# A change to a kernel

A Trainium2 kernel in Tile. Each change is traced through the code before it is run; then its result is given, and at the end why.

## The inputs

From the reference program:

~~~python
D_MODEL = 1024
BATCH = 1
SEQ = 1024
DEPTH = 1
CHUNK = 64
Q_BLOCK = 128
MIX_WIDTH = D_MODEL
GLA_WIDTH = MIX_WIDTH // 2
DSA_WIDTH = MIX_WIDTH - GLA_WIDTH
GLA_HEADS = 4
GLA_DV = GLA_WIDTH // GLA_HEADS
GLA_DK = GLA_DV // 2
GLA_QK = GLA_HEADS * GLA_DK
GLA_LOWRANK = 16
GLA_TAU = 16.0
DSA_HEADS = 8
DSA_DH = DSA_WIDTH // DSA_HEADS
IDX_HEADS = 8
IDX_DIM = 64
TOPK_MAX = 256
D_FF = 2816
LN_EPS = 1e-5
RMS_EPS = 1e-6
DEEPNORM_ALPHA = (2.0 * DEPTH) ** 0.25
DEEPNORM_BETA = (8.0 * DEPTH) ** -0.25
IN_SPLITS = (GLA_QK, GLA_QK, GLA_WIDTH, GLA_WIDTH, GLA_LOWRANK,
             DSA_WIDTH, DSA_WIDTH, DSA_WIDTH, IDX_HEADS * IDX_DIM, IDX_DIM, IDX_HEADS)
IN_TOTAL = 2 * GLA_QK + 2 * GLA_WIDTH + GLA_LOWRANK + 3 * DSA_WIDTH + IDX_HEADS * IDX_DIM + IDX_DIM + IDX_HEADS
kernel_name = "hymba_gla_dsa_macaron_deepnorm"
_drawn_inputs = setup_inputs
def setup_inputs(seed: int = 0) -> dict:
    key = jax.random.key(seed)
    ks = jax.random.split(key, 17)
    nrm = lambda k, shape, fan_in, gain=1.0: jax.random.normal(k, shape, jnp.float32) * (gain * fan_in ** -0.5)
    return {
        "x": jax.random.normal(ks[0], (BATCH, SEQ, D_MODEL), jnp.float32),
        "w_in": nrm(ks[1], (DEPTH, D_MODEL, IN_TOTAL), D_MODEL),
        "w_gla_a2": nrm(ks[2], (DEPTH, GLA_LOWRANK, GLA_QK), GLA_LOWRANK),
        "b_gla_a": 0.1 * jax.random.normal(ks[3], (DEPTH, GLA_QK), jnp.float32),
        "gla_norm_g": 1.0 + 0.02 * jax.random.normal(ks[4], (DEPTH, GLA_DV), jnp.float32),
        "w_out": nrm(ks[5], (DEPTH, MIX_WIDTH, D_MODEL), MIX_WIDTH, DEEPNORM_BETA),
        "ffn1_w_gu": nrm(ks[6], (DEPTH, D_MODEL, 2 * D_FF), D_MODEL),
        "ffn1_w_down": nrm(ks[7], (DEPTH, D_FF, D_MODEL), D_FF, DEEPNORM_BETA),
        "ffn2_w_gu": nrm(ks[8], (DEPTH, D_MODEL, 2 * D_FF), D_MODEL),
        "ffn2_w_down": nrm(ks[9], (DEPTH, D_FF, D_MODEL), D_FF, DEEPNORM_BETA),
        "ln1_g": 1.0 + 0.02 * jax.random.normal(ks[10], (DEPTH, D_MODEL), jnp.float32),
        "ln1_b": 0.02 * jax.random.normal(ks[11], (DEPTH, D_MODEL), jnp.float32),
        "ln2_g": 1.0 + 0.02 * jax.random.normal(ks[12], (DEPTH, D_MODEL), jnp.float32),
        "ln2_b": 0.02 * jax.random.normal(ks[13], (DEPTH, D_MODEL), jnp.float32),
        "ln3_g": 1.0 + 0.02 * jax.random.normal(ks[14], (DEPTH, D_MODEL), jnp.float32),
        "ln3_b": 0.02 * jax.random.normal(ks[15], (DEPTH, D_MODEL), jnp.float32),
    }
def setup_inputs(seed=0):
    import zlib
    import numpy as np
    out = dict(_drawn_inputs(seed))
    spreads = {}
    factors = {'b_gla_a': 6.666,
     'gla_norm_g': 24.136,
     'ln2_g': 2.863,
     'ln2_b': 2.716,
     'ln3_g': 8.246,
     'ln3_b': 8.229}
    for name, (base, spread) in spreads.items():
        noise = np.random.default_rng([zlib.crc32(name.encode()), seed]).standard_normal(out[name].shape)
        drawn = base * np.exp(spread * noise) if base else spread * noise
        out[name] = __import__('jax').numpy.asarray(drawn.astype(out[name].dtype))
    for name, factor in factors.items():
        out[name] = (out[name] * factor).astype(out[name].dtype)
    return out
~~~

## The kernel

This version passes the check below. Parts that the changes do not touch are left out, as marked.

~~~python
from contextlib import ExitStack, contextmanager
import concourse.bass as bass
import concourse.tile as tile
from concourse import mybir
from concourse.masks import make_identity
F32 = mybir.dt.float32
F32R = mybir.dt.float32r
BF16 = mybir.dt.bfloat16
F16 = mybir.dt.float16
I32 = mybir.dt.int32
U8 = mybir.dt.uint8
AF = mybir.ActivationFunctionType
# ... lines 13 to 15 left out
P = 128
T = 1024
D = 1024
KD = D // P
FF = 2816
NF = FF // P
NB = T // P
# ... lines 23 to 54 left out
        raw = self.raw(f"raw{i}")
# ... lines 56 to 72 left out
        return pool.tile([P, 1024], F32, tag="raw", name=name, bufs=2)
    def pair(self, name):
        return [
            self.pool.tile([P, 1024], F32R, tag=t, name=f"{t}{name}", bufs=RING) for t in ("whi", "wlo")
# ... lines 77 to 81 left out
def v_cols(t):
    return t.rearrange("p (k f) -> p k f", k=KD)
# ... lines 84 to 89 left out
class Block:
    def __init__(self, ctx, tc, aps):
# ... lines 92 to 100 left out
        self.wpool = E(tc.tile_pool(name="wpool", bufs=1))
        self.ps_pj = E(tc.tile_pool(name="ps_pj", bufs=2, space=PSUM))
# ... lines 103 to 110 left out
        self.fill = []
# ... lines 112 to 114 left out
    def in_order(self, *engines):
        body = self.nc.cur_bb.bb.instructions
        last = body[-1]
        yield
        body = self.nc.cur_bb.bb.instructions
        start = next(k for k in reversed(range(len(body))) if body[k] is last) + 1
# ... lines 121 to 132 left out
    def any_order(self):
        last = self.nc.cur_bb.bb.instructions[-1]
        yield
        body = self.nc.cur_bb.bb.instructions
        start = next(k for k in reversed(range(len(body))) if body[k] is last) + 1
        self.loose.update(i.name for i in body[start:])
    def uid(self, s):
        self._ntile += 1
        return f"{s}_{self._ntile}"
    def new_half(self, slot, names=("xh", "xl"), shape=(P, KD, HT), dt=F32R):
# ... lines 143 to 145 left out
    def new_xT(self, slots=(0, 1)):
        halves = [self.new_half(i) for i in slots]
        return [[h[j] for h in halves] for j in range(2)]
    def split_T(self, src, b, xT, k0=0, k1=KD):
# ... lines 150 to 195 left out
    def two_sums(self, hl, first, second):
        for i, name in enumerate((first, second)):
            self.sums[name] = [t[:, 4 * i : 4 * i + 4, :] for t in hl]
    def turn_in(self, src, j, name):
        pt = self.ps_tp.tile([P, 4, P], F32, tag="tp", name=self.uid("tp"))
# ... lines 201 to 203 left out
    def feed(self, b, t):
        names = ("12", "22") if b >= NB // 2 else ("11", "21")
        for i, name in enumerate(names):
# ... lines 207 to 214 left out
    def plain_weights(self, r):
        out = {}
        for k, t in enumerate(r, 1):
# ... lines 218 to 222 left out
    def quad_weights(self, r, out):
        G = self.nc.gpsimd
        a11, a21, a12, a22 = [t[:, :, f * P : (f + 1) * P] for t in r for f in range(2)]
        for srcs in ((("A11", a11), ("A12", a12)), (("A22", a22),)):
            hl = [t.rearrange("p (s k f) -> p s k f", s=2, k=4) for t in self.w.pair(self.uid("q"))]
            for i, (name, src) in enumerate(srcs):
# ... lines 229 to 234 left out
        yield
        for names, t in ((("S4", "S1"), r[1]), (("S2", "S3"), r[0])):
            hl = [q.rearrange("p (k f) -> p k f", k=4) for q in self.w.pair(self.uid("q"))]
            for i, name in enumerate(names):
                out[name] = [q[:, :, i * P : (i + 1) * P] for q in hl]
            self.w.split(hl, t)
    def product(self, bank, left, right, start=True, stop=True):
# ... lines 242 to 244 left out
        for k in range(4):
# ... lines 246 to 249 left out
            while self.fill and self.fill[0][0] <= self.step:
                self.fill.pop(0)[1]()
# ... lines 252 to 255 left out
    def c_tile(self, cp, name):
        i = self.made_c % sum(n for _, n in cp)
# ... lines 258 to 260 left out
    def quad(self, a, weights, ps, cp):
# ... lines 262 to 267 left out
        def tile(name):
            return self.c_tile(cp, name)
# ... lines 270 to 273 left out
        yield
        for _ in weights:
            pass
# ... lines 277 to 287 left out
        yield c11, c12, c21, c22
    def gate_up(self, w_gu, first, fills, ps, cp, h_dram, w_down, t_dram):
        nc = self.nc
        V = nc.vector
        def fill(items):
            assert not self.fill
            self.step = 0
            self.fill = list(items)
        def quad(g, i):
            a = {}
            w = self.quad_weights(self.quad_raw(w_gu, i * FF + 2 * g * P), a)
            next(w)
            return self.quad(a, w, ps, cp)
        def store(g, h, spare):
# ... lines 302 to 308 left out
            for m, (name, _) in enumerate(self.DOWN):
# ... lines 310 to 312 left out
        fill(fills[0])
        h = {}
        for c in "12":
            for i, a in enumerate(first):
                banks = [self.bank(ps) for _ in range(2)]
# ... lines 318 to 326 left out
        fill(fills[1])
        begun = quad(1, 0)
        next(begun)
        assert not self.fill
        yield
        store(0, [h[f, c] for f in range(2) for c in "12"], [self.c_tile(cp, "s") for _ in range(3)])
# ... lines 333 to 360 left out
    def down(self, w_down, h_dram, t_dram, ps, load, after_block, after_all=None, ordered=None):
# ... lines 362 to 384 left out
        def add(bank, r, m, i):
# ... lines 386 to 388 left out
            for n, (left, right) in enumerate(((lh, wh), (lh, wl), (ll, wh))):
# ... lines 390 to 394 left out
        def stat(b, c):
            if b not in stats:
                stats[b] = self.small.tile([P, 2, 6], F32, tag="stats", name=self.uid("st"), bufs=NB)
# ... lines 398 to 441 left out
        for m, (name, _) in enumerate(self.DOWN):
            pools = ((self.ps_tp, "tp"), (self.ps_pj, "pj")) if m % 2 else ((ps, "z"), (ps, "y"))
            out = [pool.tile([P, 512], F32, tag=t, name=self.uid("pd"), bufs=2) for pool, t in pools for _ in range(2)]
# ... lines 445 to 467 left out
    def mixer_units(self, w_in, w_out):
# ... lines 469 to 481 left out
        def gla_units(p):
            u["gq", p] = add(v_cols, [(whole, cols(C_GQ + p * P))])
            u["gk", p] = add(v_cols, [(whole, cols(C_GK + p * P))])
# ... lines 485 to 527 left out
    def proj_feat(self, u, i, xT, m=P):
        return list(self.proj_steps(u, i, xT, m))[-1]
    def proj_steps(self, u, i, xT, m=P):
        nc = self.nc
        xh, xl = xT[0][i], xT[1][i]
        wh, wl = self.w.get(u)
        pt = self.ps_pj.tile([P, 512], F32, tag="pj", name=self.uid("pf"))
        for k in range(KD):
            nc.tensor.matmul(pt[:m], wh[:, k, :m], xh[:, k, :], start=(k == 0), stop=False)
            nc.tensor.matmul(pt[:m], wh[:, k, :m], xl[:, k, :], start=False, stop=False)
            nc.tensor.matmul(pt[:m], wl[:, k, :m], xh[:, k, :], start=False, stop=(k == KD - 1))
            yield pt
    def proj_tok(self, u, b, xT):
        return list(self.tok_steps(u, b, xT))[-1]
    def tok_steps(self, u, b, xT):
        nc = self.nc
        cols = slice((b % 4) * P, (b % 4) * P + P)
        xh, xl = xT[0][b // 4], xT[1][b // 4]
        pt = self.ps_pj.tile([P, 512], F32, tag="pj", name=self.uid("pt"))
        for k in range(KD):
            wh, wl = self.w.get(u + k // 2)
            nc.tensor.matmul(pt, xh[:, k, cols], wh[:, k % 2, :], start=(k == 0), stop=False)
            nc.tensor.matmul(pt, xh[:, k, cols], wl[:, k % 2, :], start=False, stop=False)
            nc.tensor.matmul(pt, xl[:, k, cols], wh[:, k % 2, :], start=False, stop=(k == KD - 1))
            yield pt
    def index_parts(self, u, xT, ip, mT, between, later):
# ... lines 554 to 558 left out
        for i in range(2):
# ... lines 560 to 569 left out
            next(between, None)
            for t in range(4):
# ... lines 572 to 578 left out
                next(between, None)
            for _ in between:
                pass
            if i == 0:
                yield
                between = later.pop()((ik_hi, ik_lo, iq))
        yield ik_hi, ik_lo, iq
# ... lines 586 to 594 left out
    def index_scores(self, b, parts, wI, ip, sp, ps, scores):
# ... lines 596 to 600 left out
        for c0 in range(0, n, w):
            for h in range(8):
# ... lines 603 to 614 left out
                if h == 3:
                    yield
            yield
        nc.gpsimd.memset(sc[0:64, n - 64 : n], NEG)
    def search_keys(self, scores, keep, sp, tp):
# ... lines 620 to 627 left out
        for gi, grp in enumerate(((2, 3, 4, 5), (6,), (7,))):
            s = {"blocks": grp, "act": gi >= 1, "id": gi, "n": (grp[-1] + 1) * P}
            t = keep.tile([P, 3, len(grp)], I32, name=f"search{gi}")
            s.update((k, t[:, j, :]) for j, k in enumerate(("ge", "thr", "cnt")))
            state.append(s)
        def count(s, value):
            count = s["cnt"].bitcast(F32)
            for j, b in enumerate(s["blocks"]):
# ... lines 636 to 662 left out
        for s in state:
            for j, b in enumerate(s["blocks"]):
# ... lines 665 to 674 left out
        above = self.small.tile([P, 1], F32, tag="mx", name=self.uid("above"))
# ... lines 676 to 724 left out
    def gla_pair(self, p, g, gp, go, sgp, ps, masks, consts, o_dram):
# ... lines 726 to 729 left out
        az = [gp.tile([P, HT], F32, tag="ee", name=self.uid("az"), bufs=2) for _ in range(2)]
# ... lines 731 to 757 left out
        yield
        gq, gk, gv, gg = g[p]
        states = [None]
        ebl = gp.tile([P, NB], F32, tag="ebl", name=self.uid("ebl"), bufs=2)
        nc.scalar.activation(ebl, bT.rearrange("p (b t) -> p b t", t=P)[:, :, P - 1], AF.Exp, scale=1.0 / 16)
        def turned_keys(i):
# ... lines 764 to 772 left out
            nc.gpsimd.tensor_mul(ke, gk[:, ts], el)
# ... lines 774 to 780 left out
        def states_of(i, kt):
            last = NB - 1 - 4 * i
            pkv = self.ps_tp.tile([P, 4, P], F32, tag="tp", name=self.uid("pkv"))
            for j in range(min(4, last)):
                for h in range(2):
                    rows = slice(h * 64, h * 64 + 64)
                    nc.tensor.matmul(
                        pkv[rows, j, :], kt[:, j, rows], gv[:, 4 * i + j, h * P : (h + 1) * P], start=True, stop=True
# ... lines 789 to 798 left out
        for i in range(2):
            ts = slice(i * HT, (i + 1) * HT)
            if not p:
                kt = turned_keys(i)
                yield
                states_of(i, kt)
                yield
            at = go.tile([P, 4, 2, P], F32, tag="at", name=self.uid("at"), bufs=1)
            for step, L in enumerate((0, 64, 32, 16, 8, 4, 2, 1)):
                if p and L == 4:
                    kt = turned_keys(i)
                if L == 8:
                    eb = gp.tile([P, HT], F32, tag="ee", name=self.uid("eb"), bufs=2)
                    nc.scalar.activation(eb, bT[:, ts], AF.Exp, scale=1.0 / 16)
                    V.tensor_mul(qe[0][:HP], gq[:HP, ts], eb[:HP])
                    nc.gpsimd.tensor_mul(qe[1][HP:], gq[HP:, ts], eb[HP:])
                if L == 0:
                    qk = kz[1]
                    nc.gpsimd.tensor_mul(qk, gk[:, ts], gq[:, ts])
# ... lines 818 to 827 left out
                    yield
# ... lines 829 to 837 left out
                kv, qv, ev, zv = [
                    t.rearrange("p (n s l) -> p n s l", s=2, l=L) for t in (gk[:, ts], gq[:, ts], ee, kk)
# ... lines 840 to 865 left out
                yield
            if p == 1 and i == 1:
                po = [self.ps_pj.tile([P, 4, P], F32, tag="pj", name=self.uid("po")) for _ in range(2)]
            else:
                po = [t.tile([P, 4, P], F32, tag="ps", name=self.uid("po")) for t in ps]
            for j in range(4):
                b = 4 * i + j
                tk = slice(j * P, (j + 1) * P)
                for h in range(2):
                    vcols = slice(h * P, (h + 1) * P)
                    nc.tensor.matmul(po[h][:, j, :], at[:, j, h, :], gv[:, b, vcols], start=True, stop=(b == 0))
# ... lines 877 to 879 left out
                if j % 2:
                    yield
            for h in range(2):
                ss = go.tile([P, 4], F32, tag="ss", name=self.uid("ss"), bufs=2)
                og = sgp.tile([P, 4, P], F32, tag=f"og{h}", name=self.uid("og"))
                sq = go.tile([P, P], BF16, tag="sq", name=self.uid("sq"), bufs=1)
# ... lines 886 to 888 left out
                rs = go.tile([P, 4], F32, tag="grs", name=self.uid("grs"), bufs=2)
                self.rsqrt(rs, ss, 4)
                for j in range(4):
                    V.scalar_tensor_tensor(
# ... lines 893 to 895 left out
                        gg[:, 4 * i + j, h * P : (h + 1) * P],
# ... lines 897 to 903 left out
                yield
# ... lines 905 to 916 left out
    def attend(self, kst, vt, bias, q_dram, qp, ep, tp, rp, ps, begin, end):
# ... lines 918 to 920 left out
        def logits(x):
            if x >= 8 * NB:
# ... lines 923 to 932 left out
            pl = ps.tile([P, 2, 512], F32, tag="lg", name=self.uid("lg"), bufs=2)
# ... lines 934 to 972 left out
                out[b] = self.ps_pj.tile([P, 4, P], F32, tag="pj", name=self.uid("pv"))
# ... lines 974 to 996 left out
        with self.in_order():
            for x in range(3):
                logits(x)
            for p in range(4 * NB):
                b, q = divmod(p, 4)
                if q == 0:
                    cat = begin(b)
                    if b + 1 < NB and b + 1 not in self.q_tiles:
# ... lines 1005 to 1014 left out
    def run(self):
# ... lines 1016 to 1022 left out
        q_dram, k_dram = [
            [[self.dram.tile([512, HT], F32, name=f"{t}_{s}{i}") for s in ("hi", "lo")] for i in range(2)]
# ... lines 1025 to 1027 left out
        with tc.tile_pool(name="masks", bufs=1, reuse_waits="tile") as mkp:
# ... lines 1029 to 1036 left out
        firsts, seconds = range(NB // 2), range(NB // 2, NB)
        def front(n, first, blocks, held, left, ps, early, fed):
# ... lines 1039 to 1041 left out
            def turned(j, name):
                src = {"T1": (j, 0), "T3": (j + 4, 0), "T2": (j + 4, 1), "T4": (j, 1)}
                src.update({"21": (j, 1), "12": (j + 4, 0), "22": (j + 4, 1)})
                def item():
# ... lines 1046 to 1050 left out
                    if (j, name) == (0, "T1"):
                        held.pop().close()
                        pool = left.enter_context(tc.tile_pool(name=f"t1_{n}", bufs=1, reuse_waits="tile"))
                        self.sums["T1"] = [pool.tile([P, 4, HT], F32R, name=f"t1{p}_{n}") for p in ("h", "l")]
# ... lines 1055 to 1059 left out
            def spread(at, gap, items):
                return [(at + int(gap * i), turned(*item)) for i, item in enumerate(items)]
# ... lines 1062 to 1076 left out
            next(work)
            return work
        def back(n, ps, src, norm, after_block, *more):
            kept, st = ExitStack(), ExitStack()
            pools = {
                t: x.enter_context(tc.tile_pool(name=f"{t}{n}", bufs=1, side="right", reuse_waits="tile"))
# ... lines 1083 to 1085 left out
            def load():
                acc = [pools["acc_a" if b < 4 else "acc_b"].tile([P, D], F32, name=f"acc{n}_{b}") for b in range(NB)]
                for b in range(NB):
                    nc.sync.dma_start(acc[b], src[b * P : (b + 1) * P, :])
                ln.extend(self.bcast_row(pools["ln"], a[f"{norm}_{t}"], f"{t}_bc") for t in ("g", "b"))
                return acc, [pools["u"].tile([P, HT], F32, name=f"u{n}_{r}") for r in range(4)]
# ... lines 1092 to 1096 left out
        def two_pools(name):
            held, tiles = [], {}
            for which, bs in (("first", firsts), ("second", seconds)):
                held.append(ExitStack())
                pool = held[-1].enter_context(tc.tile_pool(name=f"{name}_{which}", bufs=1, side="right", reuse_waits="tile"))
                tiles.update((b, pool.tile([P, D], F32, name=f"{name}{b}")) for b in bs)
            return held, tiles
        def half_pair(pool, name):
            return [pool.tile([P, KD, HT], F32R, name=f"{name}{p}") for p in ("h", "l")]
# ... lines 1106 to 1114 left out
        with ExitStack() as st:
            xp = st.enter_context(tc.tile_pool(name="sums1", bufs=1, reuse_waits="tile"))
            for names in (("11", "21"), ("22", "12"), ("T2", "T3")):
                self.two_sums(half_pair(xp, f"b{names[0]}_"), *names)
# ... lines 1119 to 1134 left out
            for _ in work:
                pass
        xp_stack = ExitStack()
        self.xpool = xp_stack.enter_context(tc.tile_pool(name="xpool", bufs=1, reuse_waits="tile"))
        x1T = self.new_xT()
# ... lines 1140 to 1143 left out
        rest, kept = back(1, ps_ff, x[0], "ln1", norm1, lambda b, k, acc: self.split_T(acc[b], b, x1T, k, k + 4), ordered)
        ff_stack.close()
        cat_stack = ExitStack()
        with ExitStack() as s2:
# ... lines 1148 to 1151 left out
            nc.gpsimd.memset(one, 1.0)
            for b in range(TOPK // P):
                nc.gpsimd.memset(bias[b], 0.0)
                nc.gpsimd.memset(bias[b][0:64, b * P + 64 : (b + 1) * P], DROP)
            with ExitStack() as s3:
                mp = s3.enter_context(tc.tile_pool(name="mix", bufs=1, reuse_waits="tile"))
                ps = [
                    s3.enter_context(tc.tile_pool(name=f"ps_mix{i}", bufs=2, space=PSUM, reuse_waits="tile"))
                    for i in range(2)
                ]
                mT = mp.tile([P, T], F32, name="mT")
                wa2 = mp.tile([P, 256], F32, name="wa2")
                nc.sync.dma_start(wa2[R_GA : R_GA + 16, :], a["w_gla_a2"][0])
                ba = mp.tile([P, 2], F32, name="ba")
                nc.sync.dma_start(ba, a["b_gla_a"][0].rearrange("(t p) -> p t", p=P))
                gn = mp.tile([P, P], F32, name="gn")
                nc.sync.dma_start(gn, a["gla_norm_g"].to_broadcast([P, P]))
                ones = mp.tile([P, 1], F32, name="onesf")
                nc.gpsimd.memset(ones, 1.0)
                s4 = ExitStack()
                ip = [s4.enter_context(tc.tile_pool(name="idx0", bufs=1, reuse_waits="tile"))]
                rest, acc = rest
                def turned():
                    for b in range(4, NB):
                        rest[b - 4]()
                        if b > 4:
                            self.split_T(acc[b - 1], b - 1, x1T)
                        yield
                    self.split_T(acc[b], b, x1T)
                scores, later = {}, []
                parts = self.index_parts(um, x1T, ip, mT, turned(), later)
                next(parts)
                kept.close()
                raw_stack.close()
                ip += [s4.enter_context(tc.tile_pool(name=f"idx{i}", bufs=1, reuse_waits="tile")) for i in (1, 2)]
                wI = ip[2].tile([P, NB, 8], F32, name="wI")
                def early(parts):
                    self.index_weights(mT, wI, 0)
                    for b in range(TOPK // P, 4):
                        yield from self.index_scores(b, parts, wI, ip[2], sp, ps, scores)
                later.append(early)
                parts = next(parts)
                ordered.close()
                gqk = s3.enter_context(tc.tile_pool(name="gqk", bufs=1, side="right", reuse_waits="tile"))
                sgp = s3.enter_context(tc.tile_pool(name="stage", bufs=2, side="right", reuse_waits="tile"))
                def stage_split(pt, dst, t, i):
                    part = [sgp.tile([P, 512], F32R, tag=f"og{j}", name=self.uid("part")) for j in range(2)]
                    nc.scalar.activation(part[0], pt, AF.Copy)
                    nc.vector.tensor_sub(part[1], pt, part[0])
                    for j in range(2):
                        nc.sync.dma_start(dst[i][j][t * P : (t + 1) * P, :], part[j].bitcast(F32))
                def dk_items():
                    for t, u in enumerate(um["dk"]):
                        self.w.need(u, u)
                        for i in range(2):
                            stage_split(self.proj_feat(u, i, x1T), k_dram, t, i)
                            yield
                tkp = s3.enter_context(tc.tile_pool(name="search", bufs=1, side="right", reuse_waits="tile"))
                with s4:
                    self.index_weights(mT, wI, 1)
                    side = dk_items()
                    for b in range(4, NB):
                        for _ in range(2):
                            next(side)
                        for _ in self.index_scores(b, parts, wI, ip[2], sp, ps, scores):
                            pass
                tp = s3.enter_context(tc.tile_pool(name="topk", bufs=1, reuse_waits="tile"))
                gp = s3.enter_context(tc.tile_pool(name="gla", bufs=1, reuse_waits="tile"))
                go = s3.enter_context(tc.tile_pool(name="gla_out", bufs=1, reuse_waits="tile"))
                qz = [gp.tile([P, HT // 2], F32, name=f"qz{j}") for j in range(2)]
                kz = [gp.tile([P, HT], F32, name=f"kz{j}") for j in range(2)]
                heads = gp.tile([P, 2], F32, name="heads")
                nc.gpsimd.memset(heads, 0.0)
                for h in range(2):
                    nc.gpsimd.memset(heads[h * 64 : h * 64 + 64, h : h + 1], 1.0)
                qe = [go.tile([P, HT], F32, name=f"qe{h}") for h in range(2)]
                for h in range(2):
                    nc.gpsimd.memset(qe[h][(1 - h) * HP : (2 - h) * HP], 0.0)
                consts = (mT, wa2, ba, ones, heads, kz, qz, qe)
                g_in = {}
                def gla_items(p):
                    gq = gqk.tile([P, T], F32, tag="gq", name=f"gq{p}", bufs=1)
                    gk = gqk.tile([P, T], F32, tag="gk", name=f"gk{p}", bufs=1)
                    for dst, u, sc in ((gq, um["gq", p], 0.125), (gk, um["gk", p], 1.0)):
                        self.w.need(u, u)
                        for i in range(2):
                            pt = self.proj_feat(u, i, x1T)
                            nc.scalar.activation(dst[:, i * HT : (i + 1) * HT], pt, AF.Copy, scale=sc)
                            yield
                    gv = go.tile([P, NB, 256], F32, tag="gv", name=f"gv{p}", bufs=1)
                    gg = go.tile([P, NB, 256], F32, tag="gg", name=f"gg{p}", bufs=1)
                    g_in[p] = (gq, gk, gv, gg)
                    u = um["gvg", p]
                    self.w.need(u, u + 3)
                    for b in range(NB):
                        for pt in self.tok_steps(u, b, x1T):
                            yield
                        nc.scalar.activation(gv[:, b, :], pt[:, 0:256], AF.Copy)
                        nc.scalar.activation(gg[:, b, :], pt[:, 256:512], AF.Copy)
                    nc.scalar.activation(gg, gg, AF.Silu)
                    for b in range(0, NB, 2):
                        gv2 = gg[:, b : b + 2, :].rearrange("p b (h f) -> p (b h) f", h=2)
                        (nc.vector if p else nc.gpsimd).tensor_mul(gv2, gv2, gn.unsqueeze(1).to_broadcast([P, 4, P]))
                def dv_items():
                    u = um["dv"]
                    self.w.need(u, u + 3)
                    for b in range(NB):
                        st = sgp.tile([P, 512], F32, tag="og0", name=self.uid("stage"))
                        nc.scalar.activation(st, self.proj_tok(u, b, x1T), AF.Copy)
                        nc.sync.dma_start(dv_dram[b // 4][b % 4 * P : (b % 4 + 1) * P, :], st)
                        yield
                def dq_steps():
                    for i in range(2):
                        for t, u in enumerate(um["dq"]):
                            for pt in self.proj_steps(u, i, x1T):
                                yield
                            stage_split(pt, q_dram, t, i)
                def gla(p):
                    return self.gla_pair(p, g_in, gp, go, sgp, ps, masks, consts, og_dram)
                for _ in gla_items(0):
                    pass
                self.interleave(dv_items(), gla(0), 3)
                items = gla_items(1)
                for _ in range(4):
                    next(items)
                side = gla(1)
                next(side)
                def fill():
                    yield from items
                    self.w.need(um["dq"][0], um["dq"][3])
                    yield from dq_steps()
# ... lines 1283 to 1296 stand in the diff
                        b, scores[b], found[b], one, lambda: tp.tile([P, T], F32, tag="work", name=self.uid("keep"), bufs=1)
                    )
            vp0 = cat_stack.enter_context(tc.tile_pool(name="att_v0", bufs=1, side="right", reuse_waits="tile"))
            catp = cat_stack.enter_context(tc.tile_pool(name="cat", bufs=4, side="right", reuse_waits="tile"))
            q0, e0, e1, tp, q1, e2, vp, rp = [
                s2.enter_context(tc.tile_pool(name=n, bufs=1, reuse_waits="tile"))
                for n in ("att_q0", "att_e0", "att_e1", "att_t", "att_q1", "att_e2", "att_v1", "att_r")
            ]
            kst = self.new_half(0, shape=(P, 4, T))
            ep = (e0, e1, e2)
            qp = []
            for i, pool in enumerate((q0, q1)):
                qq = pool.tile([P, 8, P], F32R, name=f"qq{i}")
                ql = pool.tile([P, 2, 4, P], F32R, name=f"ql{i}")
                for e in range(2):
                    nc.gpsimd.memset(ql[64 - e * 64 : 128 - e * 64, e, :, :].bitcast(F32), 0.0)
                qp.append((qq, ql))
                self.load_q(i, q_dram, qp[i])
            vt = [p.tile([P, 4, 512], F32, name=f"vt{i}") for i, p in enumerate((vp0, vp))]
            def load_keys(i):
                cs = slice(i * HT, (i + 1) * HT)
                for e in range(2):
                    for j in range(2):
                        r0 = 64 * (e ^ j)
                        src = k_dram[i][j].rearrange("(q e d) t -> e d q t", e=2, d=64)
                        nc.sync.dma_start(kst[e][r0 : r0 + 64, :, cs].bitcast(F32), src[e])
                nc.sync.dma_start(vt[i], dv_dram[i].rearrange("(b t) f -> t b f", t=P))
            load_keys(0)
            c0 = self.new_half(1)
            cat = []
            with tc.tile_pool(name="ps_att", bufs=1, space=PSUM, reuse_waits="tile") as ps:
                def begin(b):
                    c = catp.tile([P, D], F32, tag="cat", name=self.uid("cat"))
                    cat.append(c)
                    nc.sync.dma_start(c[:, 0:512], og_dram[b * P : (b + 1) * P, :])
                    if b == 1:
                        load_keys(1)
                    return c
                def end(b, c):
                    if b < 4:
                        self.split_cat(c, b, [[c0[0]], [c0[1]]])
                    if 0 < b < 5:
                        if b == 1:
                            self.w.need(um["out"][0], um["out"][0] + 3)
                        half = x1_dram[(b - 1) * P : b * P, 0:512]
                        xh = scores[NB - 1][:, 512:]
                        nc.sync.dma_start(xh, half)
                        pt = self.proj_tok(um["out"][0], b - 1, [[c0[0]], [c0[1]]])
                        nc.vector.scalar_tensor_tensor(xh, xh, ALPHA, pt, ALU.mult, ALU.add)
                        nc.sync.dma_start(half, xh)
                self.attend(kst, vt, bias, q_dram, qp, ep, tp, rp, ps, begin, end)
        with ExitStack() as st, ExitStack() as ff_stack:
            xp = st.enter_context(tc.tile_pool(name="sums2", bufs=1, reuse_waits="tile"))
            ln_stack = ExitStack()
            lp = ln_stack.enter_context(tc.tile_pool(name="ln2", bufs=1, reuse_waits="tile"))
            g_bc = self.bcast_row(lp, a["ln2_g"], "g_bc")
            b_bc = self.bcast_row(lp, a["ln2_b"], "b_bc")
            c1 = self.new_half(0)
            catT = [[c0[j], c1[j]] for j in range(2)]
            u = um["out"][0]
            self.w.need(u, u + 3)
            for b in range(4, NB):
                self.split_cat(cat[b], b, catT)
                half = x1_dram[b * P : (b + 1) * P, 0:512]
                xh = lp.tile([P, 512], F32, tag="xh", name=self.uid("x1h"), bufs=2)
                nc.sync.dma_start(xh, half)
                pt = self.proj_tok(u, b, catT)
                nc.vector.scalar_tensor_tensor(xh, xh, ALPHA, pt, ALU.mult, ALU.add)
                nc.sync.dma_start(half, xh)
            cat_stack.close()
            raw_stack = more_raw(2)
            held, acc = two_pools("x2_")
            for b in range(NB):
                nc.sync.dma_start(acc[b], x1_dram[b * P : (b + 1) * P, :])
            u = um["out"][1]
            self.w.need(u, u + 3)
            raw = [self.quad_raw(a["ffn2_w_gu"][0], c) for c in (0, FF)]
            first = [self.plain_weights(raw[0])]
            self.two_sums(half_pair(xp, "b2_"), "11", "21")
            self.turn = 0
# ... lines 1377 to 1379 left out
            for b in range(NB):
# ... lines 1381 to 1393 left out
            for _ in work:
                pass
# ... lines 1396 to 1404 left out
    def interleave(self, main, side, n, rest=True):
        for _ in main:
            for _ in range(n):
                next(side, None)
        if rest:
            for _ in side:
                pass
# ... lines 1412 to 1449 left out
~~~

## The check

Each version is built for the chip and then run in the instruction-level simulator with its race detector on. The run must end, and the outputs must be finite and agree with the reference within bounds. A version can fail by a data race, a semaphore race, a deadlock, NaN or inf, wrong values, a read of memory that it has not written, or a refusal by the build. The simulator fills memory that was never written with NaN and refuses most reads of bytes that still belong to an earlier tile. Tile gives a tile its slot at its first write; tiles of one tag take their slots in the order in which the code first writes them, while other ready work may be reordered; a deadlock over slots is found when the kernel is built.

## Change 1, to the kernel above

~~~diff
--- before.py
+++ after.py
@@ -1283,14 +1283,14 @@
                 fill = fill()
                 with self.in_order():
                     next(fill)
-                    for n in (7,) * 8 + (8, 0, 0, 0) + (6,) * 8:
+                    for n in (7,) * 8 + (8, 0, 0, 0) + (7,) * 7 + (6,):
                         next(side)
                         for _ in range(n):
                             next(fill)
-                    for _ in fill:
-                        pass
                     for _ in side:
                         pass
+                for _ in fill:
+                    pass
                 found = self.search_keys(scores, bp, tkp, tp)
                 for b in scores:
                     bias[b] = self.keep_keys(
~~~

### Trace

1. The diff has two hunks of effect inside `run`.
 - Tuple: the last eight counts change from `(6,) * 8` to `(7,) * 7 + (6,)`. This shifts how many `fill` steps (PE matmuls on `ps_pj` tag "pj", staging in `sgp` tags "og0"/"og1", DMAs to `q_dram`) are interleaved with `side = gla(1)`.
 - Drain order: `for _ in fill` moves after `for _ in side` and out of `with self.in_order()`. The tail of `gla(1)` is now traced before the tail of `fill`. No shape or index changes.

2. How many steps does `fill` hold? `items` has already been advanced four times, which are the four yields of the gq/gk loops. What remains is `for b in range(NB)` with eight yields each from `tok_steps`, so 64. Then `dq_steps` has 2 × 4 units of eight yields, so 64 more. The total is 128.

3. How many are taken before the side tail?
 - Before: 1 + 56 + 8 + 0 + 48 = 113, and the 15 remaining are drained ahead of the side tail.
 - After: 1 + 56 + 8 + 0 + 49 + 6 = 120. Eight yields remain, and they come after the side tail. No `next(fill)` can raise StopIteration, since 120 < 128.

4. Where does `fill` stand after 120? The first 64 are the gv/gg units. The other 56 are seven dq units of eight. The generator is suspended at `yield pt` with k = 7 of the seventh unit (i = 1, t = 2). All its matmuls are traced, `stop=(k == KD - 1)` included. However, `stage_split(pt, q_dram, t, i)` runs only on the next resume, so that bank has been written and its two readers are not yet traced. Call it pt6. The preceding unit's pt5 was staged when pt6 began, at step 113.

5. Where does `side` stand? One `next(side)` passes the yield before `states`. The loop then makes 20 advances. The visible shape per i is eight `L` steps, two yields from `if j % 2`, and two from `for h in range(2)`: twelve, matching 8 + 4 in the tuple. Some lines of the `L` body are left out, but the tuple's grouping agrees. Twenty advances therefore end after the eight `L` steps of i = 1. The tail holds the `po` part of i = 1.

6. What does that tail allocate? `if p == 1 and i == 1:` gives `po = [self.ps_pj.tile([P, 4, P], F32, tag="pj", ...) for _ in range(2)]`. `ps_pj` has `bufs=2`. First-write order on "pj" is now pt5, pt6, po[0], po[1], then pt7. po[0] takes pt5's slot, which its traced `stage_split` frees. po[1] must take pt6's slot, freed only after both readers of pt6: `nc.scalar.activation(part[0], pt, AF.Copy)` and `nc.vector.tensor_sub(part[1], pt, part[0])`.

7. Can those readers be brought forward, since they are traced later and outside the in-order block? They depend on pt6 only by data, so moving them ahead of `po` looks possible. Their outputs decide it. `part[j]` has tag `og{j}` in `sgp`, and `gla_pair` writes `og = sgp.tile(..., tag=f"og{h}")` in the same pool. Tiles of one tag are first written in code order, so part[1] of unit 6 comes after the og1 tile of the gla tail, and part[0] after its og0 tile.

8. What do those og tiles need? Each normalises `po[h]` (the operand line is left out, but `po[h]` is the only result of this stage). og1 then needs po[1] complete. The chain is: po[1]'s first write waits for pt6's slot; pt6's release waits for `tensor_sub` into part[1]; part[1] waits for its turn in tag "og1" behind the gla og1; that og1 waits for po[1]. The loop is closed. `bufs=2` in `sgp` does not break it, as the obstacle is first-write order rather than slot count.

9. Does og0 offer a way out? The matmuls alternate h within each j, so with PE kept in order po[1] at j = 0 precedes po[0] at j = 1, and og0 stalls too. Even with og0 free, step 8's cycle through og1 stands.

10. Remaining place: the final unit pt7 is traced after the tail and its first write also queues behind po[1], adding nothing new. The operands of the moved code are unchanged, and the `q_dram` writes still precede `load_q` in trace order.

11. Weighing: no data hazard arises, because Tile adds the waits. The slot cycle among pj and og1 is independent of the schedule and would be met while building. The forecast is a deadlock.

Verdict before the run: it deadlocks (chance of passing: 4 in 100).

### Result

The version deadlocked.

~~~text
DeadlockException: Deadlock detected!
Tile po_1080_8755 (needed by I-8757, InstMatmult from kernel.py::876) is waiting for a slot of tag 'pj' of pool 'ps_pj' (bufs=2); all of that tag's slots are held by pf_1075_8711, po_1079_8754.
Tile lg_1325_9627 (needed by I-9628, InstMatmult from kernel.py::937) is waiting for a slot of tag 'lg' of pool 'ps_att' (bufs=2); all of that tag's slots are held by lg_1317_9609, lg_1321_9618.
Tile rw_1829_11670 (needed by I-11671, InstDMACopy from kernel.py::212) is waiting for a slot of tag 'raw' of pool 'wpool' (bufs=2); all of that tag's slots are held by raw34_9961, raw36_11662.
Tile whi34_9962 (needed by I-9965, InstActivation from kernel.py::61) is waiting for a slot of tag 'whi' of pool 'wpool' (bufs=6); all of that tag's slots are held by whi28_8319, whi29_8328, whi30_8337, whi31_9938, whi32_9947, whi33_9956.
If the tiles on a line above must be live at the same time, raise bufs= for their tag or give some of them another tag.
  line 1446, in kernel: with tile.TileContext(nc, schedule_with_timeline_sim=True) as tc:
~~~

## Trying a fix

Steps 6 to 8 found this: po_1080_8755 is po[1], po_1079_8754 is po[0], and pf_1075_8711 is pt6, whose readers are traced too late. The repair tried here is to stage unit seven within step 120. The lg, rw and whi34 lines are likely followers of the same stall.

~~~diff
--- before.py
+++ after.py
@@ -1264,7 +1264,10 @@
                     for i in range(2):
                         for t, u in enumerate(um["dq"]):
-                            for pt in self.proj_steps(u, i, x1T):
+                            steps = self.proj_steps(u, i, x1T)
+                            for _ in range(KD - 1):
+                                next(steps)
                                 yield
-                            stage_split(pt, q_dram, t, i)
+                            stage_split(next(steps), q_dram, t, i)
+                            yield
                 def gla(p):
                     return self.gla_pair(p, g_in, gp, go, sgp, ps, masks, consts, og_dram)
~~~

Each dq unit still has eight yields, so fill holds 128 and stands at 120 before the tail. Both readers of pt6 are then traced ahead of po and the gla og tiles, which breaks the cycle; pt7 begins wholly afterwards. Earlier stagings also move by one fill step against gla, but no pj tile of gla exists there. What remains is the left-out ordering code and a second fault hidden behind the lg or weight lines. Chance of passing: 85 in 100.

The patched version passed the check.

The run confirms that all the deadlock lines went with this one patch; it does not print the "og" link. The patch cures the fault for the check; it was not run on a chip. The counts and the late drain of `fill` stay, and each staging comes one step of `fill` earlier. In `gla_items` the last `yield` of `tok_steps` still precedes its readers, so a pause placed there would leave the same gap.

## Why change 1 failed

The deciding rule is that of slots and first-write order: a tile waits for its tag's slot until all uses of the slot's earlier tile are done, and, as stated with the check, tiles of one tag are first written in code order. The first run confirms the wait for the slot, not the first-write order.

Before the change, the 15 remaining steps of `fill` were drained ahead of the tail of `side`. Every query unit was therefore staged before a `po` tile on "pj" was written.

On a chip. The build stops while the instructions are being ordered, so no program exists and nothing reaches a chip.

The trace in hindsight. Step 4 decided it: 120 − 64 = 56 leaves the generator at k = 7 of the seventh unit with its readers untraced. Step 6 named the two holders, and the message prints one `pf` and one `po` as holders, with the second `po` waiting.

Steps 5, 7 and 8 rest partly on left-out lines: some lines of the `L` body and the operand of the `og` write. The patched version passed with the tuple as changed and only the pause moved behind the staging, which agrees with them. The trace named no second fault, and none showed.

To carry over. When a change moves the point at which an interleaved generator is left suspended, count to the exact `yield` and check whether a tile written there still has untraced readers. Then check whether the code traced in between needs that tile's slot, and whether code that depends on that slot also comes first on a tag that those readers write. Together the two can close a cycle.
